# A change to a kernel

A Trainium2 kernel in raw Bass. Each change is traced through the code before it is run; then its result is given, and at the end why.

## The inputs

From the reference program:

~~~python
D_MODEL = 1024
BATCH = 1
SEQ = 2048
DEPTH = 1
DEC_BATCH = 1
DEC_SEQ = 64
PAST_LEN = 512
CHUNK = 64
EPS = 1e-6
GLA_HEADS = 4
GLA_DK = 64
GLA_DV = 128
GLA_KW = GLA_HEADS * GLA_DK
GLA_VW = GLA_HEADS * GLA_DV
GLA_RANK = 16
GLA_TAU = 16.0
POOL_WINDOWS = (2, 4, 8, 16)
POOL_GROUPS = 4
POOL_GW = 128
POOL_W = POOL_GROUPS * POOL_GW
POOL_BUF = 15
GDN_HEADS = 4
GDN_DK = 128
GDN_DV = 128
GDN_KW = GDN_HEADS * GDN_DK
GDN_VW = GDN_HEADS * GDN_DV
CONV_W = 4
GDN_CONV_CH = 2 * GDN_KW + GDN_VW
N_BRANCH = 3
SPLIT_SIZES = (GLA_KW, GLA_KW, GLA_VW, GLA_RANK, GLA_VW,
               POOL_W, POOL_W,
               GDN_CONV_CH, GDN_HEADS, GDN_HEADS, GDN_VW,
               N_BRANCH * D_MODEL)
D_IN = sum(SPLIT_SIZES)
kernel_name = 'hybrid_gla_pool_gdn_stream_step'
_drawn_inputs = setup_inputs
def setup_inputs(seed: int = 0) -> dict:
    key = jax.random.key(seed)
    ks = jax.random.split(key, 24)
    f32 = jnp.float32
    def nrm(k, shape, scale):
        return jax.random.normal(k, shape, f32) * scale
    dt = jnp.exp(jax.random.uniform(ks[21], (DEPTH, GDN_HEADS), f32, math.log(1e-3), math.log(1e-1)))
    return {
        'x_prompt': nrm(ks[0], (BATCH, SEQ, D_MODEL), 1.0),
        'x_sample': nrm(ks[1], (DEC_BATCH, DEC_SEQ, D_MODEL), 1.0),
        'state_gla': nrm(ks[2], (DEPTH, DEC_BATCH, GLA_HEADS, GLA_DK, GLA_DV), 0.3),
        'state_gdn': nrm(ks[3], (DEPTH, DEC_BATCH, GDN_HEADS, GDN_DK, GDN_DV), 0.1),
        'cache_gdn_conv': nrm(ks[4], (DEPTH, DEC_BATCH, CONV_W - 1, GDN_CONV_CH), 1.0),
        'cache_pool': nrm(ks[5], (DEPTH, DEC_BATCH, POOL_BUF, POOL_W), 1.0),
        'norm_pre': 1.0 + nrm(ks[6], (DEPTH, D_MODEL), 0.05),
        'w_in': nrm(ks[7], (DEPTH, D_MODEL, D_IN), D_MODEL ** -0.5),
        'gla_wf2': nrm(ks[8], (DEPTH, GLA_RANK, GLA_KW), GLA_RANK ** -0.5),
        'gla_bf': nrm(ks[9], (DEPTH, GLA_KW), 0.1),
        'gla_norm': 1.0 + nrm(ks[10], (DEPTH, GLA_VW), 0.05),
        'gla_wo': nrm(ks[11], (DEPTH, GLA_VW, D_MODEL), GLA_VW ** -0.5),
        'pool_w': nrm(ks[12], (DEPTH, POOL_GROUPS, POOL_GW, POOL_GW), POOL_GW ** -0.5),
        'pool_scale': 1.0 + nrm(ks[13], (DEPTH, POOL_W), 0.1),
        'pool_wo': nrm(ks[14], (DEPTH, POOL_W, D_MODEL), POOL_W ** -0.5),
        'gdn_conv': nrm(ks[15], (DEPTH, CONV_W, GDN_CONV_CH), CONV_W ** -0.5),
        'gdn_a_log': jnp.log(jax.random.uniform(ks[16], (DEPTH, GDN_HEADS), f32, 1.0, 16.0)),
        'gdn_dt_bias': dt + jnp.log(-jnp.expm1(-dt)),
        'gdn_norm': 1.0 + nrm(ks[17], (DEPTH, GDN_VW), 0.05),
        'gdn_wo': nrm(ks[18], (DEPTH, GDN_VW, D_MODEL), GDN_VW ** -0.5),
        'w_out': nrm(ks[19], (DEPTH, D_MODEL, D_MODEL), D_MODEL ** -0.5),
        'norm_post': 1.0 + nrm(ks[20], (DEPTH, D_MODEL), 0.05),
    }
def setup_inputs(seed=0):
    import zlib
    import numpy as np
    out = dict(_drawn_inputs(seed))
    spreads = {}
    factors = {}
    for name, (base, spread) in spreads.items():
        noise = np.random.default_rng([zlib.crc32(name.encode()), seed]).standard_normal(out[name].shape)
        drawn = base * np.exp(spread * noise) if base else spread * noise
        out[name] = jnp.asarray(drawn.astype(out[name].dtype))
    for name, factor in factors.items():
        out[name] = (out[name] * factor).astype(out[name].dtype)
    return out
~~~

## The kernel

This version passes the check below. Parts that the changes do not touch are left out, as marked.

~~~python
from contextlib import ExitStack
import concourse.bass as bass
from concourse import mybir
F32 = mybir.dt.float32
F32R = mybir.dt.float32r
ALU = mybir.AluOpType
ACT = mybir.ActivationFunctionType
P = 128
DM = 1024
KD = DM // P
NP_ = 2048
NS_ = 64
NT = NP_ + NS_
TILES = 6
TW = NT // TILES
HEADS = 4
CHUNKS = NP_ // P
# ... lines 18 to 20 left out
LEVELS = 7
# ... lines 22 to 40 left out
LATE_GATES = CHUNKS
HALF_TOKENS = NT // 2
EARLY_GATES = 24 - LATE_GATES
F_LATE = F_GATE + EARLY_GATES
# ... lines 45 to 48 left out
A_GATE = A_CONV + 12
# ... lines 50 to 93 left out
    def load(self, sp, d, c, p, n=P):
        feat = d["feat"]
        sp.dma_start(self.inputs[:, p, :, 0:n], feat[:, R_GLA_K:R_END, bass.ds(c * P, n)]).then_inc(self.landed[p], 16)
        for half in range(2):
            rows = slice(HALF * half, HALF * half + HALF)
            sp.dma_start(self.q_pad[rows, p, half::2, 0:n],
                         feat[rows, R_GLA_Q:R_GLA_Q + 2, bass.ds(c * P, n)]).then_inc(self.landed[p], 16)
# ... lines 101 to 105 left out
        self.hi = sb("w_hi", [P, 2, KD, P], F32R)
        self.lo = sb("w_lo", [P, 2, KD, P], F32R)
# ... lines 108 to 111 left out
        self.split_ready = held.add(nc.alloc_semaphore("w_split"))
    def load(self, sp, d, f, p):
        sp.dma_start(self.raw[:, p], d["w_in"][bass.ds(f, 1)].rearrange("a p n -> p (a n)")) \
            .then_inc(self.landed[p], 16)
    def split(self, nc, pool, i, f, p):
        pool.wait_ge(self.landed[p], i * 16 + 16)
        raw = self.raw[:, p].rearrange("p (k m) -> p k m", k=KD)
        zeros = self.zero[:, 0:1].rearrange("p (a b) -> p a b", b=1).to_broadcast([P, KD, P])
        nc.gpsimd.tensor_tensor(self.hi[:, p], raw, zeros, ALU.add).then_inc(self.high_ready, 1)
        pool.wait_ge(self.high_ready, f + 1)
        nc.gpsimd.tensor_tensor(self.lo[:, p], raw, self.hi[:, p].bitcast(F32),
                                ALU.subtract).then_inc(self.split_ready, 1)
# ... lines 124 to 131 left out
        first = max(start, middle)
# ... lines 133 to 139 left out
        now = []
# ... lines 141 to 144 left out
def project_phase(nc, d, hi, lo, consts, weights, first):
    with ExitStack() as ctx, Held(nc) as held:
        def sb(name, shape, dt=F32):
            return ctx.enter_context(nc.sbuf_tensor(name, shape, dt))
        def sem(name):
            return held.add(nc.alloc_semaphore(name))
        w_hi, w_lo = weights.hi, weights.lo
# ... lines 152 to 156 left out
        Y = sb("row_y", [P, 2, ROW])
# ... lines 158 to 172 left out
        dense = ctx.enter_context(nc.psum_tensor("dense", [P, 2, 512], F32))
# ... lines 174 to 191 left out
        w_split = weights.split_ready
        dense_ready = sem("dense_ready")
        act_free = sem("act_free")
# ... lines 195 to 221 left out
        gate_stored = [sem("gate_stored0"), sem("gate_stored1")]
        feat, gates, outs = d["feat"], d["gates"], d["branch_out"]
        PARAMS = 12 * 16
        with nc.Block() as block:
            @block.gpsimd
            def _(pool):
                nc.gpsimd.memset(weights.zero[:, :], 0.0).then_inc(weights.zero_set, 1)
                pool.wait_ge(weights.zero_set, 1)
                for f in range(2):
                    weights.split(nc, pool, 0, f, f)
                for p in range(2):
                    pool.wait_ge(dense_ready, 2 * TILES - 1 + p)
                    weights.split(nc, pool, 1, 2 + p, p)
                with pool.Fori(2, F_LATE // 2) as i:
                    for p in range(2):
                        pool.wait_ge(dense_ready, i * (2 * TILES) + (p - 1) * TILES)
# ... lines 238 to 245 stand in the diff
                    pe.wait_ge(w_split, f + 1)
                    for t in range(TILES):
                        if ahead_of_tile is not None:
# ... lines 249 to 254 left out
                        for k in range(KD):
                            cols = slice(t % 3 * TW, (t % 3 + 1) * TW)
# ... lines 257 to 266 left out
                def forget_gates(b):
                    for t in range(TILES):
                        n = b * TILES + t
                        at_least(pe, side_free, n - 1)
                        nc.tensor.matmul(side[:, n % 2, 0:TW], wf2[:, b * P:(b + 1) * P],
                                         X[0:16, 0, t * TW:(t + 1) * TW], start=True, stop=True) \
                            .then_inc(side_ready, 1)
# ... lines 274 to 353 left out
                with pe.Fori(1, 3) as i:
                    conv_project(i * 2 + 2, 1, square_sums(i * 2))
# ... lines 356 to 364 stand in the diff
                    for t in range(TILES):
                        act.wait_ge(dense_ready, f * TILES + (t + 1))
                        write(t, dense[:, t % 2, 0:TW])
# ... lines 368 to 523 left out
                def gate_block(i, f, p, between=None):
                    def write(t, tile):
                        nc.scalar.copy(Y[:, p, t * TW:(t + 1) * TW], tile).then_inc(act_free, 1)
# ... lines 527 to 533 left out
# ... lines 534 to 543 stand in the diff
# ... lines 544 to 551 left out
                def low(t):
                    dve.wait_ge(hi_ready, t + 1)
                    for half, cols, own in norm_pieces(t):
                        last = nc.vector.tensor_tensor(lo[half][:, :, cols], turned[:, t % 2, :, own],
# ... lines 556 to 618 left out
                def step(ins):
                    steps[0] += 1
                    ins.then_inc(pool_step, 1)
                    dve.wait_ge(pool_step, steps[0])
# ... lines 623 to 739 left out
            def _(sp):
# ... lines 741 to 769 left out
                def load_next(f, p):
                    sp.wait_ge(w_split, f + 1)
                    weights.load(sp, d, f + 2, p)
                def store(dst, row, ready, count, stored):
                    sp.wait_ge(ready, count)
                    sp.dma_start(dst, row).then_inc(stored, 16)
# ... lines 776 to 824 left out
                with sp.Fori(0, EARLY_GATES // 2 - 2) as i:
                    for p in (1, 0):
                        load_next(i * 2 + (F_GATE + 3 - p), p)
                        sp.wait_ge(act_free, i * (2 * TILES) + (A_GATE + 2 - p) * TILES)
                        sp.dma_start(gates[:, bass.ds(i * 2 + (1 - p), 1)].rearrange("p a n -> p (a n)"),
# ... lines 830 to 850 stand in the diff
    with ExitStack() as ctx, Held(nc) as held:
        def sb(name, shape, dt=F32):
            return ctx.enter_context(nc.sbuf_tensor(name, shape, dt))
        def bank(name, shape=(P, HEADS, P)):
            return ctx.enter_context(nc.psum_tensor(name, list(shape), F32))
# ... lines 856 to 875 left out
        state = sb("state", [P, HEADS, P])
        f_last = sb("f_last", [P, 2, 2])
        F = sb("F", [P, LEVELS + 2, 2, P])
# ... lines 879 to 885 left out
        gla_state = sb("gla_state", [P, HEADS, P])
# ... lines 887 to 891 left out
        out_sb = [sb("out_gdn", [P, HEADS, P]), sb("out_gla", [P, HEADS, P])]
# ... lines 893 to 914 left out
        z_ready = held.add(nc.alloc_semaphore("z_ready"))
        z_taken = held.add(nc.alloc_semaphore("z_taken"))
        xt_products = held.add(nc.alloc_semaphore("xt_products"))
        xt_updated = held.add(nc.alloc_semaphore("xt_updated"))
        x_turned = held.add(nc.alloc_semaphore("x_turned"))
        x_taken = held.add(nc.alloc_semaphore("x_taken"))
        pairs_ready = held.add(nc.alloc_semaphore("pairs_ready"))
        pairs_masked = held.add(nc.alloc_semaphore("pairs_masked"))
        att_added = held.add(nc.alloc_semaphore("att_added"))
        h_landed = [held.add(nc.alloc_semaphore(f"h_landed{t}")) for t in range(3)]
        h_good = [held.add(nc.alloc_semaphore(f"h_good{t}")) for t in range(3)]
        gate_w_split = weights.split_ready
        def slot(r):
            return (F_LATE + r) % 2
        gate_ready = held.add(nc.alloc_semaphore("gate_ready"))
        gate_taken = held.add(nc.alloc_semaphore("gate_taken"))
        gate_stored = [held.add(nc.alloc_semaphore(f"late_gate_stored{p}")) for p in range(2)]
# ... lines 932 to 934 left out
        state_landed = held.add(nc.alloc_semaphore("state_landed"))
        state_stored = held.add(nc.alloc_semaphore("state_stored"))
        state_zero = held.add(nc.alloc_semaphore("state_zero"))
        out_stored = held.add(nc.alloc_semaphore("out_stored"))
        outg_stored = held.add(nc.alloc_semaphore("outg_stored"))
        feat, outs, gates = d["feat"], d["branch_out"], d["gates"]
        def now(eng, name, c):
            eng.wait_ge(S[name], c + (2 if name in EARLY else 1))
        def before(eng, name, c):
            assert name in EARLY, name
            eng.wait_ge(S[name], c + 1)
        def preload(eng, names):
            for name in names:
                if name in EARLY:
                    eng.sem_inc(S[name], 1)
        def half_of(h):
# ... lines 951 to 956 stand in the diff
                def load_rows(c, p, n=P):
                    g = feat[AT_G:AT_G + HEADS, R_GB, bass.ds(c * P, n)]
                    sp.dma_start(g_row[:, p, :, 0:n], g.rearrange("(a h) t -> a h t", a=1)
                                 .to_broadcast([P, HEADS, n])).then_inc(row_landed[p], 16)
                def load(c, p, n=P):
                    first.load(sp, d, c, p, n)
                    load_rows(c, p, n)
                def load_h(t):
                    cols = slice(t * TW, (t + 1) * TW)
                    for part, h in enumerate((h_hi, h_lo)):
# ... lines 967 to 976 stand in the diff
                        if swap and r == 1:
# ... lines 978 to 1065 stand in the diff
                def decay_turn(c, i, p, n):
                    pe.wait_ge(in_landed[p], i * 48 + 48)
                    transpose(ring[0][0:n, 2], inputs[:, p, R_GB - R_GLA_K, 0:n], ident).then_inc(S["gbt"], 1)
                def chunk(this, then):
# ... lines 1070 to 1084 stand in the diff
                            w = gate_w_lo if part == 2 else gate_w_hi
                            h = h_lo if part == 1 else h_hi
                            mm = matmul(gate_bank[:, T % 2, 0:TW], w[:, slot(r), k], h[:, k, t * TW:(t + 1) * TW],
# ... lines 1088 to 1123 left out
                    def state_read():
                        now(pe, "QK_taken", c)
                        now(pe, "k_dec_ready", c)
# ... lines 1127 to 1132 stand in the diff
                    def pairs(g):
# ... lines 1134 to 1155 left out
                    for l in range(1, L):
                        s = 1 << l
                        gate_products(3)
# ... lines 1159 to 1165 stand in the diff
                        mm.then_inc(z_ready, 1)
                        if l > 1:
                            for h in range(HEADS):
                                mm = transpose(x_bank[0:n, h, 0:n], XT[0:n, h, 0:n], ident[0:n, 0:n])
                            mm.then_inc(x_turned, 1)
# ... lines 1171 to 1184 stand in the diff
                            mm = matmul(halves_packed(xt_bank[0:n, h:h + 1, 0:n // 2], s)[:, 0], X[0:n, h, 0:n],
# ... lines 1186 to 1196 stand in the diff
                    gate_products(1)
# ... lines 1198 to 1200 left out
                    for h in range(HEADS):
                        matmul(ring[1][0:n, h], gla_att[0:n, h, 0:n], gla_v[0:n, h], start=True, stop=False)
                        mm = matmul(ring[1][0:n, h], q_state[:, h, 0:n], gla_state[:, h], start=False, stop=True)
                    mm.then_inc(S["Og"], 1)
                    gate_products(1)
# ... lines 1206 to 1212 stand in the diff
                        mm = matmul(ring[0][0:n, h], q_dec[:, h, 0:n], state[:, h], start=False, stop=True)
# ... lines 1214 to 1229 left out
                    gate_products(2)
                    now(pe, "dS_taken", c)
                    for h in range(HEADS):
# ... lines 1233 to 1242 stand in the diff
                copy, activation = nc.scalar.copy, nc.scalar.activation
                def head_norm(c, n, which, name, done):
# ... lines 1245 to 1251 left out
                        .then_inc(S[name + "_logs"], 1)
# ... lines 1253 to 1260 stand in the diff
                def decay_rows(c, i, p, n):
# ... lines 1262 to 1279 left out
                def forget_gates(c, i, p, n):
                    now(act, "F_diffs", c)
                    activation(F[:, :, :, 0:n], F[:, :, :, 0:n], ACT.Exp, scale=1.0 / 16).then_inc(S["F_ready"], 1)
                def chunk(this, then):
                    c, i, p, n = this
                    L = levels_of(n)
                    now(act, "vt", c)
                    before(act, "R_taken", c)
                    copy(v_tok[0:n], ring[1][0:n]).then_inc(S["vt_taken"], 1)
                    now(act, "vtg", c)
                    before(act, "dSg", c)
                    copy(gla_v[0:n], ring[0][0:n]).then_inc(S["vtg_taken"], 1)
# ... lines 1292 to 1311 stand in the diff
                    copy(U[0:n], ring[2][0:n]).then_inc(S["U_taken"], 1)
# ... lines 1313 to 1316 left out
                    gates_out(c, 4)
                    gates_out(c, 5)
# ... lines 1319 to 1333 stand in the diff
                    q = q_pad[:, p, :, 0:n]
                    for l in range(levels_of(n)):
                        for b in range(2):
                            f = second_halves(F[:, l + 1, b:b + 1, 0:n], 1 << l)
                            tt(halves_packed(QF[:, l, 2 * b:2 * b + 2, 0:n // 2], 1 << l),
                               second_halves(q[:, 2 * b:2 * b + 2], 1 << l),
                               f.to_broadcast([P, 2] + list(f.shape[2:])), ALU.mult)
                    before(pool, "Og", c)
                    for b in range(2):
                        last = tt(q_state[:, 2 * b:2 * b + 2, 0:n], q[:, 2 * b:2 * b + 2],
                                  F[:, 0, b:b + 1, 0:n].to_broadcast([P, 2, n]), ALU.mult)
                    last.then_inc(S["QF_ready"], 1)
# ... lines 1346 to 1352 stand in the diff
                       upper[0:n, 0:n].rearrange("p (a b) -> p a b", a=1).to_broadcast([n, HEADS, n]),
# ... lines 1354 to 1365 left out
                    L = levels_of(n)
                    for l in range(L):
                        s = 1 << l
                        own = second_halves(gla_att[0:n, :, 0:n], s)
# ... lines 1370 to 1376 stand in the diff
                        queries(*then)
                    if gates:
# ... lines 1379 to 1388 stand in the diff
                tt, stt, cp = nc.vector.tensor_tensor, nc.vector.scalar_tensor_tensor, nc.vector.tensor_copy
                def gate_sums(c, i, p, n):
                    dve.wait_ge(in_landed[p], i * 48 + 48)
                    before(dve, "QF_ready", c)
                    before(dve, "KF_ready", c)
                    for b in range(2):
                        last = nc.vector.tensor_tensor_scan(F[:, 0, b, 0:n], ones[:, 0:n],
                                                            inputs[:, p, R_LOGF - R_GLA_K + b, 0:n],
                                                            0.0, ALU.mult, ALU.add)
                    last.then_inc(S["b_ready"], 1)
                def decay_columns(c, i, p, n):
                    now(dve, "gbt", c)
                    cp(decay_beta[0:n, p], ring[0][0:n, 2].rearrange("p (a b) -> p a b", b=32)[:, 1:3, 0:HEADS]) \
                        .then_inc(S["gb_taken"], 1)
                    dve.wait_ge(row_landed[p], i * 16 + 16)
                    now(dve, "gb_taken", c)
                    before(dve, "kt_taken", c)
                    tt(d_col[0:n], g_row[0:n, p, :, n - 1], decay_beta[0:n, p, 0], ALU.subtract) \
                        .then_inc(S["dcol_diff"], 1)
                def gate_diffs(c, i, p, n, levels):
# ... lines 1409 to 1422 left out
                def keys(c, i, p, n):
                    now(dve, "F_ready", c)
                    before(dve, "kdtg", c)
                    cp(f_last[:, p], F[:, 0, :, n - 1])
                    for b in range(2):
# ... lines 1428 to 1434 stand in the diff
                    def over_heads(x, m=HEADS):
# ... lines 1436 to 1453 left out
                       ALU.subtract).then_inc(S["m0t_taken"], 1)
# ... lines 1455 to 1461 stand in the diff
                        now(dve, "att_masked", c)
# ... lines 1463 to 1468 left out
                    def take_pairs(g):
                        b, first, last = g // 2, LEVEL_GROUPS[g % 2].start, min(LEVEL_GROUPS[g % 2].stop, L)
                        dve.wait_ge(pairs_ready, c * HEADS + g + 1)
                        tt(masked[0:n, 2 * b:2 * b + 2, first:last, 0:n // 2].rearrange("p h l t -> p l h t"),
                           pair_bank[0:n, 0:last - first, 0:n].rearrange("p l (h t) -> p l h t", h=2),
                           level_masks[0:n, first:last, 0:n // 2].rearrange("p l (a t) -> p l a t", a=1)
                           .to_broadcast([n, last - first, 2, n // 2]), ALU.mult).then_inc(pairs_masked, 1)
# ... lines 1476 to 1482 stand in the diff
                        if l == 1:
# ... lines 1484 to 1486 left out
                        elif l <= HEADS + 1:
# ... lines 1488 to 1494 stand in the diff
                        if l == 1:
# ... lines 1496 to 1514 left out
                    def gate_outputs(name, which, z, done):
                        now(dve, name, c)
                        dve.wait_ge(out_stored if which == 0 else outg_stored, c * 16 + 16)
# ... lines 1518 to 1524 left out
                    last.then_inc(S["dS_taken"], 1)
# ... lines 1526 to 1530 left out
                    last.then_inc(S["dSg_taken"], 1)
# ... lines 1532 to 1549 stand in the diff
    THEN = 4
    def __init__(self, nc, held, offset):
        def at(name, shape):
# ... lines 1553 to 1583 left out
        for half in range(2):
# ... lines 1585 to 1591 left out
def closing_phase(nc, d, late):
    K = 12
    LAST = TILES_B - 1
    with ExitStack() as ctx, Held(nc) as held:
        def sb(name, shape, dt=F32):
            return ctx.enter_context(nc.sbuf_tensor(name, shape, dt))
        def sem(name):
            return held.add(nc.alloc_semaphore(name))
# ... lines 1600 to 1614 left out
        ROW = 4 * DM
        w_hi = over("wout_hi", hi_at, [P, KD, DM], F32R)
        w_lo = over("wout_lo", lo_at, [P, KD, DM], F32R)
# ... lines 1618 to 1637 left out
        w_high, w_split = sem("wout_high"), sem("wout_split")
# ... lines 1639 to 1686 left out
                def store(t, p, n=P):
                    y_out = d["y_prompt"][bass.ds(t * P, P), :] if n == P else d["y_sample"]
                    sp.wait_ge(result_ready, t + 1)
                    sp.dma_start(y_out, result[0:n, p]).then_inc(stored[p], 16)
# ... lines 1691 to 2079 left out
~~~

## The check

Each version is built for the chip and then run in the instruction-level simulator with its race detector on. The run must end, and the outputs must be finite and agree with the reference within bounds. A version can fail by a data race, a semaphore race, a deadlock, NaN or inf, wrong values, a read of memory that it has not written, or a refusal by the build. The simulator fills memory that was never written with NaN and refuses most reads of bytes that still belong to an earlier tile. The race detector takes semaphore waits and drains, with what follows from them, as order. Queue order serves between TensorE's matmuls and transposes, except in the row-tile case below; on another engine it does not order a compute instruction's write after an earlier compute instruction's read, whatever the distance. It also counts as data races, when nothing orders them, two engines on one PSUM bank and 32-partition quadrant, reads included; two matmuls from different row tiles of one tiling mode into one bank and quadrant; and two Pool instructions in which different Q7 cores both read or both write the same 16 partitions, the cores being counted from each operand's start partition. A wait on an engine's compute instruction covers its earlier compute instructions. Most reads of SBUF or PSUM bytes last written under another tensor's name are refused, padding included.

## Change 1, to the kernel above

~~~diff
--- before.py
+++ after.py
@@ -238,8 +238,6 @@
                         weights.split(nc, pool, i, i * 2 + p, p)
                 pool.wait_ge(dense_ready, (F_LATE - 2) * TILES)
                 weights.split(nc, pool, F_LATE // 2, F_LATE - 1, 0)
-                pool.wait_ge(dense_ready, (F_LATE - 1) * TILES)
-                weights.split(nc, pool, F_LATE // 2, F_LATE, 1)
             @block.tensor
             def _(pe):
                 def project(f, p, own, before, ahead_of_tile=None):
@@ -356,9 +354,21 @@
                     conv_project(i * 2 + 3, 0, square_sums(i * 2 + 1))
                 conv_project(8, 1, square_sums(6))
                 conv_project(9, 0, square_sums(7))
-                with pe.Fori(0, 1 + EARLY_GATES // 2) as i:
+                with pe.Fori(0, EARLY_GATES // 2) as i:
                     conv_project(i * 2 + 10, 1)
                     conv_project(i * 2 + 11, 0)
+                for n in range(TILES):
+                    u, t = n // 3, n % 3
+                    if t == 0:
+                        pe.wait_ge(w_split, F_LATE - 1 + u)
+                    pe.wait_ge(act_free, (A_GATE + EARLY_GATES - 2) * TILES + n - 1)
+                    out = dense[:, n % 2, 0:TW]
+                    for k in range(KD):
+                        cols = slice(t * TW, (t + 1) * TW)
+                        nc.tensor.matmul(out, w_hi[:, 1 - u, k], hi[1][:, k, cols], start=(k == 0), stop=False)
+                        nc.tensor.matmul(out, w_hi[:, 1 - u, k], lo[1][:, k, cols], start=False, stop=False)
+                        mm = nc.tensor.matmul(out, w_lo[:, 1 - u, k], hi[1][:, k, cols], start=False, stop=(k == KD - 1))
+                    mm.then_inc(dense_ready, 1)
             @block.scalar
             def _(act):
                 def tiles(f, write):
@@ -534,10 +544,16 @@
                 gate_block(0, F_GATE, 1, between=last_sigmoid)
                 act.wait_ge(qkv_stored[0], 6 * 16)
                 gate_block(0, F_GATE + 1, 0)
-                with act.Fori(1, EARLY_GATES // 2) as i:
+                with act.Fori(1, EARLY_GATES // 2 - 1) as i:
                     for p in (1, 0):
                         act.wait_ge(gate_stored[p], i * 16)
                         gate_block(i, i * 2 + (F_GATE + 1 - p), p)
+                for n in range(TILES):
+                    p, t = 1 - n // 3, 3 + n % 3
+                    if t == 3:
+                        act.wait_ge(gate_stored[p], (EARLY_GATES // 2 - 1) * 16)
+                    act.wait_ge(dense_ready, (F_LATE - 2) * TILES + n + 1)
+                    nc.scalar.copy(Y[:, p, t * TW:(t + 1) * TW], dense[:, n % 2, 0:TW]).then_inc(act_free, 1)
             @block.vector
             def _(dve):
                 nc.vector.memset(eps[:, :], EPS).then_inc(eps_set, 1)
@@ -830,21 +846,20 @@
                                      Y[:, p, 0:NT]).then_inc(gate_stored[p], 16)
                 for p in range(2):
                     sp.wait_ge(qkv_stored[p], 6 * 16)
-                for c in range(2):
-                    first.load(sp, d, c, c)
-                for n in range(EARLY_GATES - 4, EARLY_GATES - 1):
+                first.load(sp, d, CHUNKS, 0, NS_)
+                first.load(sp, d, 0, 1)
+                for n in range(EARLY_GATES - 4, EARLY_GATES - 2):
                     p = 1 - n % 2
                     store(gates[:, n], Y[:, p, 0:NT], act_free, (A_GATE + n + 1) * TILES, gate_stored[p])
-                    if n < EARLY_GATES - 2:
-                        load_next(F_LATE - 2 + n - (EARLY_GATES - 4), 1 - (n - (EARLY_GATES - 4)))
-                n = EARLY_GATES - 1
-                for t in range(0, TILES, 2):
-                    at = slice(t * TW, (t + 2) * TW)
-                    store(gates[:, n, at], Y[:, 0, at], act_free, (A_GATE + n) * TILES + t + 2, gate_stored[0])
+                    load_next(F_LATE - 2 + n - (EARLY_GATES - 4), 1 - (n - (EARLY_GATES - 4)))
+                for n, tiles, p in ((0, (3, 6), 1), (1, (3, 5), 0), (1, (5, 6), 0)):
+                    at = slice(tiles[0] * TW, tiles[1] * TW)
+                    store(gates[:, EARLY_GATES - 2 + n, at], Y[:, p, at], act_free,
+                          (A_GATE + EARLY_GATES - 2) * TILES + n * 3 + tiles[1] - 3, gate_stored[p])
                 sp.wait_ge(caches_stored, 4 * 16)
                 sp.wait_ge(h_saved, 2 * 16)
                 sp.wait_ge(gate_stored[1], EARLY_GATES // 2 * 16)
-                sp.wait_ge(gate_stored[0], (EARLY_GATES // 2 + TILES // 2 - 1) * 16)
+                sp.wait_ge(gate_stored[0], (EARLY_GATES // 2 + 1) * 16)
 def chunk_phase(nc, d, consts, h_hi, h_lo, late, weights, first):
     TURNS = LEVELS - 2
     LEVEL_GROUPS = (range(0, 4), range(4, LEVELS))
@@ -951,6 +966,8 @@
             return slice(64 * (h % 2), 64 * (h % 2) + 64)
         def levels_of(n):
             return n.bit_length() - 1
+        def missing(n):
+            return LEVELS - levels_of(n)
         with nc.Block() as block:
             @block.sync
             def _(sp):
@@ -967,10 +984,10 @@
                         sp.dma_start(h[:, :, cols].bitcast(F32), d["h_second"][:, part, :, cols]) \
                             .then_inc(h_landed[t], 16)
                 def load_gate_w(c, r, half):
-                    weights.load(sp, d, c * 2 + (F_LATE + r - half * LATE_GATES), slot(r))
+                    weights.load(sp, d, c * 2 + (F_LATE - 2 + r - half * LATE_GATES), slot(r))
                 def gate_traffic(c, half, next_half, swap=False):
                     if next_half is not None:
-                        sp.wait_ge(gate_w_split, c * 2 + (F_LATE + 1))
+                        sp.wait_ge(gate_w_split, c * 2 + (F_LATE - 1))
                         load_gate_w(c + 1, 0, next_half)
                     for T in range(TILES):
                         r, t = T // 3, T % 3
@@ -978,88 +995,82 @@
                             sp.wait_ge(gate_ready, c * TILES + (T + 1))
                             load_h(t)
                         sp.wait_ge(gate_taken, c * TILES + (T + 3))
-                        sp.dma_start(gates[:, bass.ds(c * 2 + (EARLY_GATES + r - half * LATE_GATES), 1),
+                        sp.dma_start(gates[:, bass.ds(c * 2 + (EARLY_GATES - 2 + r - half * LATE_GATES), 1),
                                            half * HALF_TOKENS + t * TW:half * HALF_TOKENS + (t + 1) * TW]
                                      .rearrange("p a n -> p (a n)"), gate_row[:, T % 2]) \
                             .then_inc(gate_stored[T % 2], 16)
                         if T == 0 and next_half is not None:
-                            sp.wait_ge(gate_w_split, c * 2 + (F_LATE + 2))
+                            sp.wait_ge(gate_w_split, c * 2 + F_LATE)
                             load_gate_w(c + 1, 1, next_half)
-                def store(c, n=P):
+                def store(c, tok, n=P):
                     now(sp, "outg_ready", c)
-                    sp.dma_start(outs[:, 0:4, bass.ds(c * P, n)], out_sb[1][:, :, 0:n]).then_inc(outg_stored, 16)
+                    sp.dma_start(outs[:, 0:4, bass.ds(tok * P, n)], out_sb[1][:, :, 0:n]).then_inc(outg_stored, 16)
                     now(sp, "out_ready", c)
-                    sp.dma_start(outs[:, 8:12, bass.ds(c * P, n)], out_sb[0][:, :, 0:n]).then_inc(out_stored, 16)
+                    sp.dma_start(outs[:, 8:12, bass.ds(tok * P, n)], out_sb[0][:, :, 0:n]).then_inc(out_stored, 16)
+                def store_states(c, gdn, gla):
+                    now(sp, "dS_taken", c)
+                    now(sp, "dSg_taken", c)
+                    sp.dma_start(d[gdn].rearrange("h d v -> d h v"), state[:, :, :]).then_inc(state_stored, 16)
+                    for h in range(HEADS):
+                        sp.dma_start(d[gla][h], gla_state[half_of(h), h]).then_inc(state_stored, 16)
                 sp.sem_inc(out_stored, 16)
                 sp.sem_inc(outg_stored, 16)
                 for q in range(2):
                     sp.sem_inc(gate_stored[q], 16)
-                for c in range(2):
-                    load_rows(c, c)
+                load_rows(CHUNKS, 0, NS_)
+                load_rows(0, 1)
                 sp.dma_start(masks[:, :], d["masks"]).then_inc(masks_landed, 16)
                 for t in range(3):
-                    sp.sem_inc(h_good[t], CHUNKS // 2)
-                def outputs(c, p):
-                    store(c)
-                    load(c + 2, p)
+                    sp.sem_inc(h_good[t], CHUNKS // 2 + 1)
+                sp.wait_ge(state_zero, 1)
+                sp.dma_start(state[:, :, :], d["state_gdn"].rearrange("h d v -> d h v")).then_inc(state_landed, 16)
+                for h in range(HEADS):
+                    sp.dma_start(gla_state[half_of(h), h], d["state_gla"][h]).then_inc(state_landed, 16)
+                def outputs(c, tok, p):
+                    store(c, tok)
+                    load(tok + 2, p)
+                gate_traffic(0, 0, None)
+                store_states(0, "new_gdn_sample", "new_gla_sample")
+                store(0, CHUNKS, NS_)
+                load(1, 0)
                 with sp.Fori(0, CHUNKS // 4 - 1) as i:
                     for p in range(2):
-                        gate_traffic(i * 2 + p, 0, 0)
-                        outputs(i * 2 + p, p)
-                gate_traffic(CHUNKS // 2 - 2, 0, 0)
-                outputs(CHUNKS // 2 - 2, 0)
-                gate_traffic(CHUNKS // 2 - 1, 0, 1, swap=True)
+                        gate_traffic(i * 2 + (1 + p), 0, 0)
+                        outputs(i * 2 + (1 + p), i * 2 + p, 1 - p)
+                gate_traffic(CHUNKS // 2 - 1, 0, 0)
+                outputs(CHUNKS // 2 - 1, CHUNKS // 2 - 2, 1)
+                gate_traffic(CHUNKS // 2, 0, 1, swap=True)
                 for t in range(3):
                     if t == 2:
-                        outputs(CHUNKS // 2 - 1, 1)
+                        outputs(CHUNKS // 2, CHUNKS // 2 - 1, 0)
                     sp.wait_ge(h_landed[t], 2 * 16)
                     sp.sem_inc(h_good[t], CHUNKS // 2)
                 with sp.Fori(CHUNKS // 4, CHUNKS // 2 - 1) as i:
                     for p in range(2):
-                        gate_traffic(i * 2 + p, 1, 1)
-                        outputs(i * 2 + p, p)
-                gate_traffic(CHUNKS - 2, 1, 1)
-                store(CHUNKS - 2)
-                load(CHUNKS, 0, NS_)
-                gate_traffic(CHUNKS - 1, 1, None)
-                store(CHUNKS - 1)
-                now(sp, "dS_taken", CHUNKS - 1)
-                now(sp, "dSg_taken", CHUNKS - 1)
-                sp.dma_start(d["new_gdn_prompt"].rearrange("h d v -> d h v"), state[:, :, :]) \
-                    .then_inc(state_stored, 16)
-                for h in range(HEADS):
-                    sp.dma_start(d["new_gla_prompt"][h], gla_state[half_of(h), h]).then_inc(state_stored, 16)
-                sp.wait_ge(state_stored, 5 * 16)
-                sp.dma_start(state[:, :, :], d["state_gdn"].rearrange("h d v -> d h v")).then_inc(state_landed, 16)
-                for h in range(HEADS):
-                    sp.dma_start(gla_state[half_of(h), h], d["state_gla"][h]).then_inc(state_landed, 16)
-                sp.wait_ge(out_stored, 16 * 4)
-                sp.wait_ge(outg_stored, 16 * 4)
+                        gate_traffic(i * 2 + (1 + p), 1, 1)
+                        outputs(i * 2 + (1 + p), i * 2 + p, 1 - p)
+                gate_traffic(CHUNKS - 1, 1, 1)
+                store(CHUNKS - 1, CHUNKS - 2)
+                gate_traffic(CHUNKS, 1, None)
+                sp.wait_ge(out_stored, 16 * 5)
+                sp.wait_ge(outg_stored, 16 * 5)
                 for q in range(2):
-                    sp.wait_ge(gate_stored[q], 16 * (LATE_GATES * TILES // 2 + 1))
+                    sp.wait_ge(gate_stored[q], 16 * ((CHUNKS + 1) * TILES // 2 + 1))
                 late.load_in_chunk_phase(sp, d)
-                store(CHUNKS, NS_)
-                now(sp, "dS_taken", CHUNKS)
-                now(sp, "dSg_taken", CHUNKS)
-                sp.dma_start(d["new_gdn_sample"].rearrange("h d v -> d h v"), state[:, :, :]) \
-                    .then_inc(state_stored, 16)
-                for h in range(HEADS):
-                    sp.dma_start(d["new_gla_sample"][h], gla_state[half_of(h), h]).then_inc(state_stored, 16)
+                store_states(CHUNKS, "new_gdn_prompt", "new_gla_prompt")
+                store(CHUNKS, CHUNKS - 1)
                 sp.wait_ge(state_stored, 10 * 16)
                 sp.wait_ge(out_stored, 16 * (CHUNKS + 2))
                 sp.wait_ge(outg_stored, 16 * (CHUNKS + 2))
-                for q in range(2):
-                    sp.wait_ge(gate_stored[q], 16 * (LATE_GATES * TILES // 2 + 1))
-            def per_chunk(eng, chunk, first_round=0):
-                with eng.Fori(first_round, CHUNKS // 2 - 1) as i:
+            SAMPLE, FIRST, SECOND = (0, 0, 0, NS_), (1, 0, 1, P), (2, 1, 0, P)
+            LAST = (CHUNKS, CHUNKS // 2, 0, P)
+            def per_chunk(eng, chunk):
+                chunk(SAMPLE, FIRST)
+                chunk(FIRST, SECOND)
+                with eng.Fori(1, CHUNKS // 2) as i:
                     chunk((i * 2, i, 0, P), (i * 2 + 1, i, 1, P))
                     chunk((i * 2 + 1, i, 1, P), (i * 2 + 2, i + 1, 0, P))
-                i = CHUNKS // 2 - 1
-                sample = (CHUNKS, i + 1, 0, NS_)
-                chunk((CHUNKS - 2, i, 0, P), (CHUNKS - 1, i, 1, P))
-                chunk((CHUNKS - 1, i, 1, P), sample)
-                chunk(sample, None)
-            FIRST_CHUNK = (0, 0, 0, P)
+                chunk(LAST, None)
             @block.tensor
             def _(pe):
                 matmul, transpose = nc.tensor.matmul, nc.tensor.transpose
@@ -1070,15 +1081,15 @@
                     c, i, p, n = this
                     I = inputs[:, p]
                     L = levels_of(n)
-                    sample = then is None
+                    sample = n == NS_
                     steps = [0]
                     def gate_products(count):
                         count *= 3
-                        for g in range(steps[0], 0 if sample else steps[0] + count):
+                        for g in range(steps[0], steps[0] + count):
                             T, k, part = g // (3 * KD), g // 3 % KD, g % 3
                             r, t = T // 3, T % 3
                             if g % (9 * KD) == 0:
-                                pe.wait_ge(gate_w_split, c * 2 + (F_LATE + r + 1))
+                                pe.wait_ge(gate_w_split, c * 2 + (F_LATE + r - 1))
                             if k == 0 and part == 0:
                                 pe.wait_ge(gate_taken, c * TILES + (T + 1))
                                 pe.wait_ge(h_good[t], c + 1)
@@ -1127,6 +1138,8 @@
                         before(pe, "dS_taken", c)
                         if sample:
                             pe.wait_ge(state_landed, 5 * 16)
+                        elif isinstance(c, int) and c == 1:
+                            pe.wait_ge(state_zero, 2)
                         for h in range(HEADS):
                             mm = matmul(ring[2][0:n, h], k_dec[:, h, 0:n], state[:, h], start=True, stop=True)
                         mm.then_inc(S["R"], 1)
@@ -1159,7 +1172,7 @@
                         if l == 1:
                             now(pe, "m0t_taken", c)
                         else:
-                            pe.wait_ge(xt_updated, c * (LEVELS - 1) + (l - 1))
+                            pe.wait_ge(xt_updated, c * (LEVELS - 1) + missing(n) + (l - 1))
                         for h in range(HEADS):
                             mm = matmul(halves_packed(z_bank[0:n, h:h + 1, 0:n // 2], s)[:, 0], M[0:n, h, 0:n],
                                         second_halves(XT[0:n, h:h + 1, 0:n], s)[:, 0], start=True, stop=True)
@@ -1171,14 +1184,14 @@
                         between[l]()
                         if l == 1:
                             gate_products(2)
-                        if l == 3 and not sample:
+                        if l == 3 and then is not None:
                             now(pe, "diag_taken", c)
                             decay_turn(*then)
                         if l == LEVELS - 1:
                             state_read()
-                        pe.wait_ge(z_taken, c * (LEVELS - 1) + l)
+                        pe.wait_ge(z_taken, c * (LEVELS - 1) + missing(n) + l)
                         if l > 1:
-                            pe.wait_ge(x_taken, c * TURNS + (l - 1))
+                            pe.wait_ge(x_taken, c * TURNS + missing(n) + (l - 1))
                         else:
                             now(pe, "X_ready", c)
                         for h in range(HEADS):
@@ -1186,11 +1199,12 @@
                                         halves_packed(Z[0:n, h:h + 1, 0:n // 2], s)[:, 0], start=True, stop=True)
                         mm.then_inc(xt_products, 1)
                     if L < LEVELS:
+                        gate_products(3)
                         key_turns()
                         state_read()
                     gate_products(3)
                     now(pe, "U0_ready", c)
-                    pe.wait_ge(xt_updated, c * (LEVELS - 1) + (L - 1))
+                    pe.wait_ge(xt_updated, c * (LEVELS - 1) + missing(n) + (L - 1))
                     for h in range(HEADS):
                         mm = matmul(ring[2][0:n, h], XT[0:n, h, 0:n], U[0:n, h], start=True, stop=True)
                     mm.then_inc(S["U"], 1)
@@ -1206,7 +1220,7 @@
                     now(pe, "kdtg_taken", c)
                     now(pe, "q_dec_ready", c)
                     now(pe, "U_taken", c)
-                    if not sample:
+                    if then is not None:
                         now(pe, "gb_taken", then[0])
                     for h in range(HEADS):
                         matmul(ring[0][0:n, h], att[0:n, h, 0:n], U[0:n, h], start=True, stop=False)
@@ -1233,10 +1247,13 @@
                         mm = transpose(ring[1][:, h, 0:n], sq[1][0:n, h], ident[0:n, 0:n])
                     mm.then_inc(S["OgT"], 1)
                     gate_products(2)
-                    assert sample or steps[0] == 6 * 3 * KD
+                    assert steps[0] == 6 * 3 * KD
                 pe.wait_ge(pad_set, 1)
                 preload(pe, PE_)
-                decay_turn(*FIRST_CHUNK)
+                pe.sem_inc(z_ready, missing(NS_))
+                pe.sem_inc(x_turned, missing(NS_))
+                pe.sem_inc(xt_products, missing(NS_))
+                decay_turn(*SAMPLE)
                 per_chunk(pe, chunk)
             @block.scalar
             def _(act):
@@ -1253,8 +1270,6 @@
                     now(act, name + "_logs", c)
                     activation(rstd[0:n, which], logs[0:n, which], ACT.Exp, scale=-0.5).then_inc(S[done], 1)
                 def gates_out(c, t):
-                    if isinstance(c, int) and c == CHUNKS:
-                        return
                     act.wait_ge(gate_ready, c * TILES + (t + 1))
                     act.wait_ge(gate_stored[t % 2], c * (TILES // 2 * 16) + (t // 2 + 1) * 16)
                     copy(gate_row[:, t % 2], gate_bank[:, t % 2, 0:TW]).then_inc(gate_taken, 1)
@@ -1292,20 +1307,21 @@
                     gates_out(c, 0)
                     gates_out(c, 1)
                     for l in range(2, L):
-                        act.wait_ge(x_turned, c * TURNS + (l - 1))
+                        act.wait_ge(x_turned, c * TURNS + missing(n) + (l - 1))
                         copy(X[0:n, :, 0:n], x_bank[0:n, :, 0:n]).then_inc(x_taken, 1)
+                        if l in (4, 5):
+                            gates_out(c, l - 2)
                         if then is not None:
                             if l == 2:
                                 decay_rows(*then)
                             elif l == 3:
                                 decay_diffs(*then)
                             elif l == 4:
-                                gates_out(c, 2)
                                 decay_matrix(*then)
-                            elif l == 5:
-                                gates_out(c, 3)
                             elif l == 6:
                                 forget_gates(*then)
+                    if L < LEVELS:
+                        forget_gates(*then)
                     now(act, "kdtg", c)
                     copy(gla_k[0:n], ring[0][0:n, 0:2]).then_inc(S["kdtg_taken"], 1)
                     now(act, "U", c)
@@ -1319,15 +1335,16 @@
                 use_log_exp_tables(nc)
                 act.wait_ge(eps_ready, 1)
                 preload(act, ACT_)
+                act.sem_inc(x_taken, missing(NS_))
                 act.sem_inc(gate_taken, 2)
                 for step in (decay_rows, decay_diffs, decay_matrix, forget_gates):
-                    step(*FIRST_CHUNK)
+                    step(*SAMPLE)
                 per_chunk(act, chunk)
             @block.gpsimd
             def _(pool):
                 tt = nc.gpsimd.tensor_tensor
                 def split_gate_w(c, r):
-                    weights.split(nc, pool, c + (F_LATE + r) // 2, c * 2 + (F_LATE + r), slot(r))
+                    weights.split(nc, pool, c + (F_LATE + r) // 2 - 1, c * 2 + (F_LATE - 2 + r), slot(r))
                 def queries(c, i, p, n):
                     now(pool, "F_ready", c)
                     before(pool, "kdtg", c)
@@ -1346,7 +1363,7 @@
                 def chunk(this, then):
                     c, i, p, n = this
                     I = inputs[:, p]
-                    gates = then is not None and then[3] == P
+                    gates = then is not None
                     now(pool, "dec_ready", c)
                     before(pool, "O", c)
                     tt(att[0:n, :, 0:n], dec[0:n, :, 0:n],
@@ -1370,7 +1387,7 @@
                         ins = tt(own, own, halves_packed(masked[0:n, :, l, 0:n // 2], s), ALU.add)
                         if l < L - 1:
                             ins.then_inc(att_added, 1)
-                            pool.wait_ge(att_added, c * (LEVELS - 1) + (l + 1))
+                            pool.wait_ge(att_added, c * (LEVELS - 1) + missing(n) + (l + 1))
                         else:
                             ins.then_inc(S["gla_att_ready"], 1)
                     if then is not None:
@@ -1379,10 +1396,10 @@
                         pool.wait_ge(gate_ready, c * TILES + TILES)
                         split_gate_w(c + 1, 1)
                 preload(pool, POOL_)
+                pool.sem_inc(att_added, missing(NS_))
                 pool.wait_ge(pad_set, 1)
                 pool.wait_ge(masks_landed, 16)
-                split_gate_w(0, 1)
-                queries(*FIRST_CHUNK)
+                queries(*SAMPLE)
                 per_chunk(pool, chunk)
             @block.vector
             def _(dve):
@@ -1428,7 +1445,11 @@
                         k = inputs[:, p, b:b + 1, 0:n].to_broadcast([P, LEVELS + 1, n])
                         last = tt(KF[:, :, b, 0:n], k, F[:, 1:LEVELS + 2, b, 0:n], ALU.mult)
                     last.then_inc(S["KF_ready"], 1)
-                def chunk(this, then, opening=False):
+                def zero_states():
+                    dve.wait_ge(state_stored, 5 * 16)
+                    nc.vector.memset(state[:, :, :], 0.0)
+                    nc.vector.memset(gla_state[:, :, :], 0.0).then_inc(state_zero, 1)
+                def chunk(this, then):
                     c, i, p, n = this
                     I = inputs[:, p]
                     L = levels_of(n)
@@ -1455,7 +1476,9 @@
                     now(dve, "M0_ready", c)
                     tt(X[0:n, :, 0:n], over_heads(ident[0:n, 0:n]), X[0:n, :, 0:n],
                        ALU.subtract).then_inc(S["X_ready"], 1)
-                    if opening:
+                    if isinstance(c, int) and c == 1:
+                        zero_states()
+                    if n == NS_:
                         keys(*this)
                     def queries_keys():
                         now(dve, "QK", c)
@@ -1476,7 +1499,7 @@
                     ahead = {4: range(0, 4), 5: range(4, LEVELS)}
                     for l in range(1, L):
                         s = 1 << l
-                        dve.wait_ge(z_ready, c * (LEVELS - 1) + l)
+                        dve.wait_ge(z_ready, c * (LEVELS - 1) + missing(n) + l)
                         level = level_masks[0:n, l:l + 1, 0:n // 2].to_broadcast([n, HEADS, n // 2])
                         tt(halves_packed(Z[0:n, :, 0:n // 2], s), halves_packed(z_bank[0:n, :, 0:n // 2], s),
                            halves_packed(level, s), ALU.mult).then_inc(z_taken, 1)
@@ -1488,7 +1511,7 @@
                             take_pairs(l - 2)
                         else:
                             values()
-                        dve.wait_ge(xt_products, c * (LEVELS - 1) + l)
+                        dve.wait_ge(xt_products, c * (LEVELS - 1) + missing(n) + l)
                         new = second_halves(XT[0:n, :, 0:n], s)
                         tt(new, new, halves_packed(xt_bank[0:n, :, 0:n // 2], s),
                            ALU.subtract).then_inc(xt_updated, 1)
@@ -1532,18 +1555,18 @@
                     gate_outputs("OT", 0, R_GDN_Z, "out_ready")
                     gate_outputs("OgT", 1, R_GLA_Z, "outg_ready")
                 nc.vector.memset(eps[:, :], EPS).then_inc(eps_ready, 1)
-                nc.vector.memset(state[:, :, :], 0.0)
+                nc.vector.memset(F[:, LEVELS, :, 0:NS_], 0.0)
                 nc.vector.memset(gla_state[:, :, :], 0.0).then_inc(state_zero, 1)
                 dve.wait_ge(state_zero, 1)
                 preload(dve, DVE_)
+                dve.sem_inc(z_taken, missing(NS_))
+                dve.sem_inc(xt_updated, missing(NS_))
                 dve.sem_inc(pairs_masked, 1)
-                decay_columns(*FIRST_CHUNK)
-                gate_sums(*FIRST_CHUNK)
-                gate_diffs(*FIRST_CHUNK, range(LEVELS))
+                decay_columns(*SAMPLE)
+                gate_sums(*SAMPLE)
+                gate_diffs(*SAMPLE, range(LEVELS))
                 dve.wait_ge(masks_landed, 16)
-                chunk(FIRST_CHUNK, (1, 0, 1, P), opening=True)
-                chunk((1, 0, 1, P), (2, 1, 0, P))
-                per_chunk(dve, chunk, 1)
+                per_chunk(dve, chunk)
 class LateWeights:
     BYTES = 4
     FIRST = 3
~~~

### Trace

1. Hunks in order.
- Project/Pool: the split of block `F_LATE` is dropped.
- Project/PE: the `Fori` is one round shorter. A six-tile tail is added on `dense[:, n % 2]`, `w_hi/w_lo[:, 1 - u]` and `hi[1]/lo[1]`.
- Project/Act: the gate loop is one round shorter, and a tail copies into `Y[:, p, 3..5]`.
- Project/SP: loads sample inputs to slot 0 and chunk 0 to slot 1, stores half rows of gates 6 and 7, and has new totals.
- Chunk phase: `missing`, gate weight and row indices, `store(c, tok)`, `store_states`, initial state load, sample first.
- `per_chunk`: constants SAMPLE, FIRST, SECOND, LAST.
- PE/Act/Pool/DVE: gate work in the sample chunk, `missing` offsets and preloads, `zero_states`, and a memset of `F[:, LEVELS]`.

2. Constants. CHUNKS = 16, EARLY_GATES = 8, TILES = 6, TW = 352, LEVELS = 7. The old sequence splits `F_LATE - 1` into slot 0 and `F_LATE` into slot 1, each with landed index `F_LATE // 2`. So F_LATE is odd, `slot(0)` = 1 and `slot(1)` = 0.

3. Project weights. Are blocks F_LATE-2 and F_LATE-1 in the slots that the tail reads? The Pool loop ends at F_LATE-2 in slot 1, and the kept split puts F_LATE-1 in slot 0. The tail reads slot `1 - u` after `w_split >= F_LATE - 1 + u`, which matches. Splitting F_LATE-1 waits for `(F_LATE - 2) * TILES`, so block F_LATE-3 has left slot 0.

4. `dense` reuse. Tile n has act index (A_GATE+6)*6+n. It needs tile n-2 taken, hence a count of that index minus 1, which is the wait. Earlier blocks end on half 1 and n = 0 uses half 0. The Act tail waits for `(F_LATE - 2) * TILES + n + 1`, the matching dense count. Each accumulation has start at k = 0 and stop at k = 7, in its own bank.

5. `Y` reuse. Gates 0, 2, 4 go through p = 1 and gates 1, 3, 5 through p = 0. The tail waits for `gate_stored[p] >= 48`, three stores. The SP stores at base+3, base+5 and base+6 match tiles 0–2, 3–4 and 5. Final counts are p = 1: 3+1 = 4, and p = 0: 3+2 = 5; both waits say so.

6. Which gate halves are written? Sample and chunks 1–8 (half 0) give rows `c*2 + 6 + r` = 6..23. Chunks 9–16 (half 1) give `c*2 + 6 + r - 16` = 8..23. Half 1 of rows 6 and 7 comes from the project tail, columns 1056..2111 from `hi[1]`. Nothing is missing or doubled.

7. Weights in the chunk phase. Chunk 0 reads the F_LATE-2 and F_LATE-1 splits left by the project phase. Raw blocks F_LATE and F_LATE+1 are loaded by the two `load_next` calls. Would `gate_traffic(0, 0, None)` starve chunk 1? No, those two are chunk 1's blocks. `gate_traffic(1,...)` waits for `F_LATE + 1`, meaning F_LATE has been split, then loads block F_LATE+2 into slot 1. Pool's index for r = 0, c = 1 is `1 + F_LATE//2 - 1`, so it waits for F_LATE//2+1 landings in slot 1, which is right. Chunk 15 has `then` set, so it splits chunk 16's blocks; SP loaded them in `gate_traffic(15 - 1, ...)` and its like.

8. The last step's load naming is corrected: chunk 16's weights are loaded by `gate_traffic(CHUNKS - 1, 1, 1)`, which calls `load_gate_w(16, ...)`. It waits for F_LATE+29, the split of chunk 15's first block made during chunk 14. It therefore does not wait on Pool's chunk 15 work, and no cycle forms.

9. Second-half `h`. `h_good` is 9 at first and serves c = 0..8. After the swap in c = 8 it is 17 and serves c up to 16. `gate_stored` ends at 1 + 17*3 = 52, the value waited for. `out_stored >= 16*5` is initial + sample + three prompt chunks, where the old 4 was initial + three.

10. Input slots. FIRST (i = 0, slot 1) waits for 48, the project load. SECOND (i = 1, slot 0) waits for 96: sample plus `load(1, 0)`. c = 3 takes token chunk 2, loaded by `outputs(1, 0, 1)`. c = 14 stores token chunk 13 and loads 15 into slot 0, and LAST is (16, 8, 0), token chunk 15. `row_landed` follows with 16 per load. `Fori(1, 8)` covers c = 2..15.

11. Level counters in the sample, L = 6, missing 1. `z_ready`: preload 1, wait at l = 1 is 2, after five levels 6, equal to c = 1's base. `z_taken`, `xt_updated` and `xt_products` count alike. `x_turned` and `x_taken`: 1+4 = 5 = TURNS. `att_added`: 1+5 = 6, first wait `0 + 1 + 1` after one increment. `pairs_masked` counts groups, four in both shapes; its waits in left-out lines keep their base.

12. Gate products in the sample. A full chunk gives 3*6+2 = 20 units in the level loop. The sample gives 3*5+2 = 17, then the added `gate_products(3)`. The assert `steps[0] == 6 * 3 * KD` thus holds for both. Can Act block PE? `gates_out(c, 2)` and `(c, 3)` follow the copies at l = 4 and 5, as in a full chunk. The wait for tile 3 comes after the l = 5 `x_taken`, so PE leaves its level loop and reaches the same 20 units before anything needs more from Act. Tile 5 needs only tile 3 taken. No cycle shows.

13. Next-chunk steps inside the sample. `decay_turn` is at l = 3, Act's rows, diffs and matrix at l = 2, 3, 4, all within L = 6. `forget_gates` at l = 6 would be skipped; `if L < LEVELS: forget_gates(*then)` supplies it. DVE's `ahead` keys 4 and 5 are reached. The lines that call `gate_sums` and `keys(*then)` are left out.

14. Never-written bytes. `activation(F[:, :, :, 0:n] ...)` and `keys` read all levels, and n = 64 has no level 6. Is `F[:, 7]` written before the sample? `nc.vector.memset(F[:, LEVELS, :, 0:NS_], 0.0)` does exactly that index and width, and `dve.wait_ge(state_zero, 1)` covers it. Act reads after `F_diffs`. exp(0) is 1, finite. `QF` uses `levels_of(n)` only. A second range of level-6 columns is not read before chunk 1 writes n = 128.

15. State before the sample. `gla_state` is zeroed, SP waits for `state_zero >= 1`, then five DMAs reach 80, on which PE waits. The dropped `state` memset is replaced by a full load. The DVE update follows PE's `dS`, hence that wait.

16. State between sample and prompt. SP waits for `dS_taken` and `dSg_taken`, then stores five pieces to 80. `zero_states` waits for 80 and so also follows DVE's own updates. PE's reads in O and Og precede its `dS` products. PE in c = 1 waits for `state_zero >= 2` before R and Og. Could DVE stop here for ever? SP needs only the sample's six `gate_taken` and its states; PE and Act finish these without DVE's chunk 1. The second set of stores takes `state_stored` to 160, after every state update.

17. Early sample load. `first.load(sp, d, CHUNKS, 0, NS_)` reads tokens 2048..2111 in the project phase, where the earlier code read 0..255. `qkv_stored[p] >= 6 * 16` stands before it; whether every other row's store covers these tokens by then lies in left-out lines. `late.load_in_chunk_phase` now runs beside a 128-token chunk; it still follows all gate stores, and its addresses are left out.

18. Weighing. All printed counts close, operands keep legal shapes and memories, and no cycle was found. The riskiest new access is DVE's zeroing of `state` and `gla_state`; `dve.wait_ge(state_stored, 5 * 16)` and PE's `pe.wait_ge(state_zero, 2)` close it. The residual risk is in the unseen store order of step 17 and the unseen `then` calls of step 13. The forecast is a pass.

Verdict before the run: it passes the check (chance of passing: 79 in 100).

### Result

The version passed the check. It also gave the right result on a Trainium2 chip.

## Why change 1 passed

A near version deadlocked:

~~~text
DeadlockException: Deadlock detected!
simulate(): machine quiescent with 9 timeline(s) still parked — deadlock:
  Core 0: PE waits for DVE, DVE waits for PE.
  The program has branches, so an instruction said to be still to come may never run.
  Core 0: PE is stuck at I-8325 (EventSemaphore, just before kernel.py:1196): z_taken (Sem173) is 5 and must be >= 7. DVE I-10746 (TensorTensor, kernel.py:1497) would add 1, but DVE is stuck at it; 23 more instructions would add to it.
[cut]
~~~

From that version to this one (the hunks that bear on the fault; 7 others are left out):

~~~diff
--- before.py
+++ after.py
@@ -967,4 +967,6 @@
         def levels_of(n):
             return n.bit_length() - 1
+        def missing(n):
+            return LEVELS - levels_of(n)
         with nc.Block() as block:
             @block.sync
@@ -1188,7 +1190,7 @@
                         if l == LEVELS - 1:
                             state_read()
-                        pe.wait_ge(z_taken, c * (LEVELS - 1) + l)
+                        pe.wait_ge(z_taken, c * (LEVELS - 1) + missing(n) + l)
                         if l > 1:
-                            pe.wait_ge(x_taken, c * TURNS + (l - 1))
+                            pe.wait_ge(x_taken, c * TURNS + missing(n) + (l - 1))
                         else:
                             now(pe, "X_ready", c)
@@ -1249,4 +1251,7 @@
                 pe.wait_ge(pad_set, 1)
                 preload(pe, PE_)
+                pe.sem_inc(z_ready, missing(NS_))
+                pe.sem_inc(x_turned, missing(NS_))
+                pe.sem_inc(xt_products, missing(NS_))
                 decay_turn(*SAMPLE)
                 per_chunk(pe, chunk)
@@ -1493,5 +1500,5 @@
                     for l in range(1, L):
                         s = 1 << l
-                        dve.wait_ge(z_ready, c * (LEVELS - 1) + l)
+                        dve.wait_ge(z_ready, c * (LEVELS - 1) + missing(n) + l)
                         level = level_masks[0:n, l:l + 1, 0:n // 2].to_broadcast([n, HEADS, n // 2])
                         tt(halves_packed(Z[0:n, :, 0:n // 2], s), halves_packed(z_bank[0:n, :, 0:n // 2], s),
@@ -1553,4 +1560,6 @@
                 dve.wait_ge(state_zero, 1)
                 preload(dve, DVE_)
+                dve.sem_inc(z_taken, missing(NS_))
+                dve.sem_inc(xt_updated, missing(NS_))
                 dve.sem_inc(pairs_masked, 1)
                 decay_columns(*SAMPLE)
~~~

The easiest break is the level counters. They are waited on as `c * (LEVELS - 1)` plus a level, yet the sample chunk has L = 6 and passes only five levels. It now runs as c = 0, so every later chunk would start one short.

The line that keeps this right is `pe.wait_ge(z_taken, c * (LEVELS - 1) + missing(n) + l)`, paired with `dve.sem_inc(z_taken, missing(NS_))`. `z_ready` is treated the same way, and both counters then stand at 6 when c = 1 begins.

The near version shows the loss. After the sample, `z_taken` is 5. PE at c = 1, l = 1 waits for 6 + 1 = 7, exactly the printed numbers. PE has just raised `z_ready` from 5 to 6, but DVE waits for `c * (LEVELS - 1) + l` = 7 before its first Z product, likely the TensorTensor I-10746. Each waits for the other.

The rule comes from the code and the message: a threshold computed from the chunk number must be reached by the increments really made, without any that come only after that wait. `x_turned`, `x_taken`, `xt_products`, `xt_updated` and `att_added` carry the same one-count offset; their failures alone were not run. In the passing kernel before the change the sample came last, so its shortfall had no later chunk to reach.

The trace in hindsight. The forecast was right, and step 11 decided it: preload 1 plus five levels gives 6.

Step 7 is false where it says "SP loaded them in `gate_traffic(15 - 1, ...)`": `gate_traffic(15, ...)` loads chunk 16's blocks, as step 8 corrects.

Step 12 rests on left-out lines. The printed `gate_products` calls total 29 units in either shape (20 + 9), and the assert needs 48, so 19 are unseen. It also skips `gates_out(c, 2)`, which needs 24 units while PE waits for the l = 5 copy.

Steps 13, 14 and 17 also lean partly on left-out lines. The pass settles their doubts in the simulator, and the correct result on the chip agrees.

To carry over. When a shorter chunk moves from the end of a loop to its front, recount every semaphore whose threshold is the chunk number times a fixed step, and check that both its first wait and the next chunk's base match the increments made.
